# A change to a kernel

A Trainium2 kernel in raw Bass. Each change is traced through the code before it is run; then its result is given, and at the end why.

## The inputs

From the reference program:

~~~python
D_MODEL = 2048
BATCH = 1
SEQ = 256
DEPTH = 2
N_EVEN = (DEPTH + 1) // 2
N_ODD = DEPTH // 2
H_A = 8
DA = 64
W_A_QK = H_A * 2 * DA
W_A_V = H_A * 2 * DA
Q_BLOCK = 128
H_B = 8
DK_B = 128
DV_B = 128
W_B = H_B * DK_B
CHUNK = 64
AB_SIZES = (W_A_QK, W_A_QK, W_A_V, W_B, H_B * DV_B, H_B * DV_B, W_B, W_B)
AB_IN = sum(AB_SIZES)
AB_MIX = W_A_V + H_B * DV_B
CONV_W = 3
D_FF = 4 * D_MODEL
EPS = 1e-6
kernel_name = "hybrid_diffattn_hgrn2_shortconv_encoder"
_drawn_inputs = setup_inputs
def setup_inputs(seed: int = 0) -> dict:
    key = jax.random.key(seed)
    ks = jax.random.split(key, 16)
    nrm = lambda k, shape, scale: jax.random.normal(k, shape, jnp.float32) * scale
    return {
        "x": nrm(ks[0], (BATCH, SEQ, D_MODEL), 1.0),
        "mix_norm_g": 1.0 + nrm(ks[1], (DEPTH, D_MODEL), 0.02),
        "mlp_norm_g": 1.0 + nrm(ks[2], (DEPTH, D_MODEL), 0.02),
        "final_norm_g": 1.0 + nrm(ks[3], (D_MODEL,), 0.02),
        "ab_w_in": nrm(ks[4], (N_EVEN, D_MODEL, AB_IN), D_MODEL ** -0.5),
        "ab_w_out": nrm(ks[5], (N_EVEN, AB_MIX, D_MODEL), AB_MIX ** -0.5),
        "diff_lambda": nrm(ks[6], (N_EVEN, 4, DA), 0.1),
        "diff_subln_g": 1.0 + nrm(ks[7], (N_EVEN, 2 * DA), 0.02),
        "hgrn_lb": nrm(ks[8], (2, DEPTH + 1, W_B), 0.1),
        "hgrn_norm_g": 1.0 + nrm(ks[9], (N_EVEN, H_B * DV_B), 0.02),
        "conv_w_in": nrm(ks[10], (N_ODD, D_MODEL, 3 * D_MODEL), D_MODEL ** -0.5),
        "conv_w": nrm(ks[11], (N_ODD, CONV_W, D_MODEL), CONV_W ** -0.5),
        "conv_w_out": nrm(ks[12], (N_ODD, D_MODEL, D_MODEL), D_MODEL ** -0.5),
        "mlp_w_up": nrm(ks[13], (DEPTH, D_MODEL, D_FF), D_MODEL ** -0.5),
        "mlp_w_down": nrm(ks[14], (DEPTH, D_FF, D_MODEL), D_FF ** -0.5),
    }
def setup_inputs(seed=0):
    import zlib
    import numpy as np
    out = dict(_drawn_inputs(seed))
    spreads = {}
    factors = {}
    for name, (base, spread) in spreads.items():
        noise = np.random.default_rng([zlib.crc32(name.encode()), seed]).standard_normal(out[name].shape)
        drawn = base * np.exp(spread * noise) if base else spread * noise
        out[name] = __import__('jax').numpy.asarray(drawn.astype(out[name].dtype))
    for name, factor in factors.items():
        out[name] = (out[name] * factor).astype(out[name].dtype)
    return out
~~~

## The kernel

This version passes the check below. Parts that the changes do not touch are left out, as marked.

~~~python
from contextlib import ExitStack
import concourse.bass as bass
import numpy as np
from concourse import mybir
F32 = mybir.dt.float32
F32R = mybir.dt.float32r
U32 = mybir.dt.uint32
ALU = mybir.AluOpType
ACT = mybir.ActivationFunctionType
AX_X = mybir.AxisListType.X
P = 128
T = 256
NT = T // P
# ... lines 14 to 17 left out
HEADS = 8
# ... lines 19 to 22 left out
HALVES = 4
LEVELS = [1, 2, 4, 8, 16, 32, 64, 128]
PROJ_AT = 0
OUT_AT = PROJ_AT + HEADS * 8
# ... lines 27 to 33 left out
STAGE_ROUNDS = [ROUNDS, CONV_ROUNDS, ROUNDS]
# ... lines 35 to 45 left out
STAGE_AT = [MLP0_AT, CONV_AT, MLP1_AT]
PAIR_L0 = HEADS + CB // 2
# ... lines 48 to 56 left out
OUT_HALVES = [(0, hd) for hd in range(6)] + [(1, hd) for hd in range(6)] + [
    (0, 6), (1, 6), (0, 7), (1, 7)] + [(cb, hd) for cb in (2, 3) for hd in range(HEADS)]
MIX_AT = {1: 1, 3: 2, 7: 3, 11: 4, 14: 5, 16: 6}
# ... lines 60 to 65 stand in the diff
    def at(self, name, n):
        return n * len(self.names) + (self.names.index(name) + 1)
def buffer_of(r, block):
    return (1 - r + {"B11": 0, "B12": 1, "B22": 2, "B21": 1}[block]) % 3
def loads_before(st, r, block):
    order = [(k, q, b) for k in range(3) for q in range(1, STAGE_ROUNDS[k])
             for b in ("B11", "B12", "B22", "B21")]
    at = order.index((st, r, block))
    return sum(buffer_of(q, b) == buffer_of(r, block) for _, q, b in order[:at])
def build(nc, x, mix_norm_g, mlp_norm_g, final_norm_g, ab_w_in, ab_w_out, diff_lambda, diff_subln_g,
          hgrn_lb, hgrn_norm_g, conv_w_in, conv_w, conv_w_out, mlp_w_up, mlp_w_down, out):
    with ExitStack() as ctx:
# ... lines 78 to 81 left out
        def sem(name):
            return ctx.enter_context(nc.semaphore(name))
        raw = sb("raw", [P, 8, 4, 512])
        w_hi = sb("w_hi", [P, HALVES, 2, 512], F32R)
        w_lo = sb("w_lo", [P, HALVES, 2, 512], F32R)
# ... lines 87 to 97 left out
        ident = sb("ident", [P, P])
# ... lines 99 to 108 left out
        def carve(flat, at, pattern=None, **sizes):
# ... lines 110 to 128 left out
        on = carve(in_raw, 6912, "p (a b) -> p a b", n=512, a=4)
# ... lines 130 to 170 left out
        M = [m01[:, 0], m01[:, 1], m23[:, 0], m23[:, 1]]
        BANK = {"P1": M[0], "P6": M[0], "P7": M[1], "P4": M[1], "P5": M[2], "P3": M[2], "P2": M[2]}
        def chunks(banks):
            return banks[:].rearrange("p a (b t) -> p (a b) t", t=T)
        landed = [sem(f"landed{i}") for i in range(RAW)]
        first_half = sem("first_half")
# ... lines 177 to 182 stand in the diff
        const_pool = sem("const_pool")
        rows_T = sem("rows_T")
# ... lines 185 to 189 left out
        norm_lo = [sem(f"norm_lo{i}") for i in range(4)]
# ... lines 191 to 198 left out
        copied = Steps(sem("copied"), ["P1", "C22", "C12", "C21"])
# ... lines 200 to 255 left out
        def count(scale, const, base, step, i):
            if isinstance(i, int):
                return scale * (base + step * i) + const
            return i * (scale * step) + (scale * base + const)
# ... lines 260 to 264 left out
            return base - sum(STAGE_SLOTS[:max(st - 1, 0)]) + PLAIN * max(st - 1, 0)
        def raw_at(base):
# ... lines 267 to 280 stand in the diff
            each, before = (64, 0) if base < MLP0_AT else (16, 48 * (MLP0_AT // RAW))
            uses = ring_at(base) // RAW + 1
            if raw_at(base) == 0:
                before -= 32
            return i * (each * step // RAW) + (each * uses + before)
        def split_hi(eng, base, step, i, ks=(0, 1)):
            if base >= TOTAL:
                return
            slot = raw_at(base)
            if base == 0:
                eng.wait_ge(first_half, 32)
            elif 0 in ks:
                eng.wait_ge(landed[slot], landed_at(base, step, i))
            for k in ks:
                if base == 0 and k == 1:
                    eng.wait_ge(landed[0], landed_at(0, 0, 0))
                ring = (2 * base + k) % HALVES
                if 2 * base + k >= HALVES:
                    eng.wait_ge(w_used, count(2, k + 1 - HALVES, base, step, i))
                nc.scalar.activation(w_hi[:, ring], raw[:, raw_slot(base), 2 * k:2 * k + 2], ACT.Copy
                                     ).then_inc(hi_ready, 1)
        def split_lo(eng, base, step, i, ks=(0, 1)):
            if base >= TOTAL:
                return
            slot = raw_slot(base)
            for k in ks:
                ring = (2 * base + k) % HALVES
                eng.wait_ge(hi_ready, count(2, k + 1, base, step, i))
                nc.vector.tensor_tensor(w_lo[:, ring], raw[:, slot, 2 * k:2 * k + 2],
                                        w_hi[:, ring].bitcast(F32), ALU.subtract
                                        ).then_inc(lo_ready, 1)
        def x_at(tile, kt, tt):
            return tile[:, tt, kt]
        def y_at(tile, kt, tt):
            return tile[:, kt, tt * P:(tt + 1) * P]
# ... lines 316 to 333 stand in the diff
        def slot_of(st, r, name):
            first = STAGE_AT[st] + PLAIN + (r - 1) * ROUND_SLOTS
# ... lines 336 to 383 left out
        def hi_of(eng, entry, src):
            if entry >= HALVES:
                eng.wait_ge(w_used, entry - HALVES + 1)
            nc.scalar.activation(w_hi[:, entry % HALVES], src, ACT.Copy).then_inc(hi_ready, 1)
        def lo_of(eng, entry, src):
            eng.wait_ge(hi_ready, entry + 1)
            nc.vector.tensor_tensor(w_lo[:, entry % HALVES], src,
                                    w_hi[:, entry % HALVES].bitcast(F32), ALU.subtract
                                    ).then_inc(lo_ready, 1)
# ... lines 393 to 397 left out
        def _(sp):
            def head_columns(c, j, at):
                return lambda q: ab_in[:, 4 * j + q, 4 * c:4 * c + 4, at, :]
            def parameter_loads():
                for at, n, src in ((G_MLP, 32, mlp_norm_g.rearrange("a (k p) -> (a k) p", p=P)),
# ... lines 403 to 405 left out
                    sp.dma_start(rows_a[at:at + n, :], src).then_inc(rows_in, 16)
                sp.dma_start(rows_b[:, :], hgrn_lb.rearrange("a b (k p) -> (a b k) p", p=P)
                             ).then_inc(rows_in, 16)
                sp.dma_start(lam4[:].rearrange("p a b -> p (a b)"),
# ... lines 410 to 415 stand in the diff
                                 ).then_inc(x_in[p], 16)
                load(sp, p, 0, 0, head_columns(p // 4, p % 4, 0), 4)
                if p == 3:
                    parameter_loads()
            with sp.Fori(0, HEADS - 1) as i:
                for p in range(8):
                    load(sp, 8 + p, 8, i,
                         lambda q: head_columns(p // 4, p % 4, bass.ds(i + 1, 1))(q)
                         .rearrange("p a b n -> p (a b) n"), 4)
            def out_tile(p, q):
                cb, hd = OUT_HALVES[2 * p + q // 2]
                return ab_out[:, hd, q % 2, cb * 512:(cb + 1) * 512]
            for p in range(len(OUT_HALVES) // 2):
                load(sp, OUT_AT + p, 0, 0, lambda q: out_tile(p, q), 4)
            def stage(st):
                at, last = STAGE_AT[st], STAGE_ROUNDS[st]
# ... lines 432 to 440 left out
                def load_block(r, block, free):
# ... lines 442 to 445 left out
                    for k in range(2):
                        if free is not None:
                            sp.wait_ge(lo_ready, 2 * (free + k) + 2)
                        elif block == "B22":
                            sp.wait_ge(s_low, 4 * st + 2 * k + 2)
                        sp.dma_start(blocks[buf][:, k], first[:, kt + 4 * k:kt + 4 * k + 4, col:col + 512]
                                     ).then_inc(landed_b[buf][k], 16)
                def load_down(r, m):
                    for k in range(2):
                        n = d_at(st, r, m, k)
                        if r == 1 and m < 2 and st == 0:
                            sp.wait_ge(s_low, 4 * st + 2 * m + k + 1)
                        elif r == 1 and m < 2:
                            sp.wait_ge(lo_ready, 2 * (at + 6 + m) + k + 1)
                        else:
                            two = (r, m - 2) if m > 1 else (r - 1, m + 6)
                            sp.wait_ge(lo_ready, 2 * slot_of(st, two[0], f"D{two[1]}") + k + 1)
                        if st != CONV:
                            kt, col = 8 * (r - 1) + 4 * half_of(r, m) + 2 * k, m // 2 * 512
                            src = down[:, kt:kt + 2, col:col + 512]
                        elif r % 2:
                            kt, col = 4 * (m % 4) + 2 * k, 512 * (r - 1 + m // 4)
                            src = cin[:, kt:kt + 2, col:col + 512]
                        else:
                            cb, half = OUT_PRODUCT[m]
                            kt, col = 4 * (r - 2 + half) + 2 * k, 512 * cb
                            src = cout[:, kt:kt + 2, col:col + 512]
                        sp.dma_start(raw_d[:, n % 4], src).then_inc(landed_d[n % 4], 16)
                for p in range(4):
                    load_plain(p)
                if st == 0:
                    sp.wait_ge(mix_dve.sem, mix_dve.at("lo", HEADS - 1))
# ... lines 478 to 503 left out
                if st == 2:
                    sp.wait_ge(lo_ready, 2 * slot_of(st, ROUNDS - 1, "P2") + 4)
# ... lines 506 to 511 left out
            for tt in range(NT):
                for half in range(2):
                    sp.wait_ge(fin_dve, 2 * tt + half + 1)
                    store(sp, tt, half)
            sp.wait_ge(stored, 16 * CB * NT)
        @block.gpsimd
        def _(pool):
            nc.gpsimd.memset(ident[:], 1.0).then_inc(const_pool, 1)
# ... lines 520 to 551 left out
            for d in range(2):
                for lv in range(7):
                    m = LEVELS[lv]
                    part = mask[:, lv].rearrange("p (a b c) -> p a b c", b=2, c=m)[:, :, 1 - d]
                    lo = m * d
# ... lines 557 to 566 left out
            def mix(n):
# ... lines 568 to 584 left out
                def k_level(d, lv):
                    m = LEVELS[lv - 1]
                    if d == 1:
                        src = dst = kin[:, 1]
                    else:
                        src, dst = kin[:, 0] if lv == 1 else lk[:, lv - 2], lk[:, lv - 1]
# ... lines 591 to 596 left out
                def combine(lv):
                    m = LEVELS[lv]
                    dst = kin[:, 0] if lv == 0 else lk[:, lv - 1]
# ... lines 600 to 638 left out
            def stage(st):
                for r in range(1, STAGE_ROUNDS[st]):
                    for name in ("P7", "P6", "P4"):
# ... lines 642 to 648 left out
                        else:
                            last = {"P6": "P5", "P4": "P6"}[name]
                            pool.wait_ge(lo_ready, 2 * (slot_of(st, r, last) + 1) + 2)
# ... lines 652 to 656 left out
            for tt in range(NT):
                mean = meansq[:, tt:tt + 1]
                pool.wait_ge(fin_rstd, 3 * tt + 1)
                nc.gpsimd.tensor_scalar(mean, mean, 1.0 / D, EPS, ALU.mult, ALU.add
                                        ).then_inc(fin_rstd, 1)
# ... lines 662 to 674 stand in the diff
                    kt = 4 * cb + 2 * b + q
                    for tt in range(NT):
                        ins = nc.tensor.transpose(M[b][:, q * T + tt * P:q * T + (tt + 1) * P],
# ... lines 678 to 685 stand in the diff
            nc.tensor.wait_ge(norm_lo[n], 2 * j + 2)
# ... lines 687 to 692 stand in the diff
            def transpose_parameters():
                pe.wait_ge(mix_rows_in, 16)
                pe.wait_ge(rows_in, 16 * ROWS_DMAS)
                pe.wait_ge(par_act, 1)
                nc.tensor.transpose(M[3][:, 0:121], rows_a[0:121, :], ident[0:121, 0:121])
                nc.tensor.transpose(M[3][:, 128:176], rows_b[:, :], ident[0:48, 0:48]
                                    ).then_inc(rows_T, 1)
            def head_product(c, j, base, step, i, n, ks=(0, 1)):
                if j == 0 and 0 in ks and not isinstance(n, int):
                    pe.wait_ge(pair_read[c], n)
                multiply(pe, base, step, i, x_at, xT_hi, xT_lo, 4 * j, pair[c], j == 0 and 0 in ks,
                         j == 3 and 1 in ks, ks)
            def hook(k, n):
# ... lines 706 to 752 left out
                if k == 3:
# ... lines 754 to 756 left out
                    for tile in range(NT):
                        cols = slice(tile * P, (tile + 1) * P)
# ... lines 759 to 775 left out
                if k == 5:
                    pe.wait_ge(mix_act.sem, mix_act.at("aT", n))
                    pe.wait_ge(mix_dve.sem, mix_dve.at("P1", n))
                    for g, rhs in enumerate((proj_a[:, :, 2], proj_b[:, :, 0])):
                        for tt in range(NT):
                            for st in range(NT):
                                lhs = (aT[:, st, tt * P:(tt + 1) * P] if g == 0 else
                                       att[:, st, int(st != tt)])
                                ins = nc.tensor.matmul(
                                    M[0][:, (2 * g + tt) * P:(2 * g + tt + 1) * P], lhs, rhs[:, st],
                                    start=st == 0, stop=st == NT - 1)
                    mark(ins, "oAB")
                if k == 6:
                    pe.wait_ge(mix_dve.sem, mix_dve.at("on", n))
                    for g in range(4):
                        ins = nc.tensor.transpose(M[3][:, g * P:(g + 1) * P], on[:, g], ident[:])
# ... lines 792 to 806 stand in the diff
                for q in range(16):
                    if q in MIX_AT:
# ... lines 809 to 812 left out
                    head_product(p // 4, p % 4, 8 + p, 8, i, i + 1, (q % 2,))
                hook(MIX_AT[16], i)
            for q, (cb, hd) in enumerate(OUT_HALVES):
                if q in LAST_MIX_AT:
                    hook(LAST_MIX_AT[q], HEADS - 1)
                if q == LAST_LEVELS_AT:
                    hook("levels", HEADS - 1)
                if q == 0 or hd >= 6 and cb == 0:
                    pe.wait_ge(mix_dve.sem, mix_dve.at("lo", max(hd, 5)))
                if hd == 0:
                    pe.wait_ge(pair_read[cb % 2], HEADS + cb // 2)
# ... lines 824 to 827 left out
            def stage(st):
                at, norm, last = STAGE_AT[st], st + 1, STAGE_ROUNDS[st]
                before = [PAIR_L0, PAIR_MLP0, PAIR_CONV][st]
                def product(r, name):
# ... lines 832 to 839 left out
                    if name == "P6":
                        pe.wait_ge(copied.sem, copied.at("P1", n))
                    if name == "P3":
                        pe.wait_ge(copied.sem, copied.at("C22", n))
                    if name == "P4":
# ... lines 845 to 847 left out
                    if r == 1 and name in ("P5", "P7", "P6", "P3"):
                        pe.wait_ge(s_low, 4 * st + ("P5", "P7", "P6", "P3").index(name) + 1)
                    more = name in ("P6", "P3", "P4")
                    hi, lo = form(st, name)
                    at_slot = slot_of(st, r, name)
                    for k in range(4):
                        if k == 2 and r == 1 and name == "P1":
                            if st == CONV:
                                conv_turn("u", 0, 1)
# ... lines 857 to 871 stand in the diff
                def down(r, m):
                    cb, half = m // 2, half_of(r, m)
# ... lines 874 to 882 left out
                def last_down():
                    cb = CB - 1
                    pe.wait_ge(pair_read[cb % 2], before + 2 * (ROUNDS - 1) + cb // 2)
                    for tt in range(NT):
                        for n in range(4):
                            m, k = 6 + n // 2, n % 2
                            entry = 2 * slot_of(st, ROUNDS, f"D{m}") + k
                            if tt == 0:
                                pe.wait_ge(lo_ready, entry + 1)
                            for q in range(2):
                                kt = 8 * ((ROUNDS - 1) % 2) + 4 * half_of(ROUNDS, m) + 2 * k + q
                                end = n == 3 and q == 1
# ... lines 895 to 899 left out
                                mm = nc.tensor.matmul(pair[cb % 2][:, tt], y_at(yT_lo, kt, tt),
                                                      w_hi[:, entry % HALVES, q],
                                                      start=False, stop=end)
                            if tt == 0 and n == 3:
                                mm.then_inc(fin_product, 1)
                            if tt == 1:
                                mm.then_inc(w_used, 1)
# ... lines 907 to 917 left out
                def conv_turn(which, n, tt):
# ... lines 919 to 925 left out
                    if which == "u":
                        pe.wait_ge(cv_u, u_made(n, tt))
                        src = u_block(tt)
                    else:
                        pe.wait_ge(cv_b, b_made(n, tt))
                        src = b_block(n, tt)
# ... lines 932 to 969 left out
                if st == CONV:
                    for r in range(1, last):
                        for name in ROUND:
# ... lines 973 to 980 left out
                            if r % 2 and name in ("P3", "D4"):
                                conv_turn("b", r - 1, int(name == "D4"))
                            if r == 2 and name in ("P1", "D0"):
                                conv_turn("b", 1, int(name == "D0"))
                            if name in ("P2", "D6"):
                                conv_turn("u", r, int(name == "P2"))
                    for m in range(8):
                        if m >= 4 and m % 2 == 0:
                            gain_transpose_pe(3, m // 2 - 2)
                        out_product(last, m)
                    return
                for r in range(1, ROUNDS):
                    for name in ROUND:
                        if name[0] == "P":
# ... lines 995 to 1001 stand in the diff
                turn(ROUNDS - 1, "C11")
                for m in range(8):
                    if st == 0 and m >= 4 and m % 2 == 0:
                        gain_transpose_pe(2, m // 2 - 2)
                    if st == 2 and m >= 6:
                        if m == 6:
                            last_down()
                        continue
# ... lines 1010 to 1012 left out
        @block.scalar
# ... lines 1014 to 1021 stand in the diff
                        ins = nc.scalar.activation(
                            xT_hi[:, :, kt], of_tokens(M[b], q), ACT.Copy,
                            scale=gains[:, GAIN_OF[n] + kt:GAIN_OF[n] + kt + 1])
                        if n:
                            ins = nc.scalar.activation(
                                x_pair(n - 1, kt), of_tokens(M[b], q), ACT.Copy,
                                scale=gains[:, GAIN_OF[n] + kt:GAIN_OF[n] + kt + 1])
                    ins.then_inc(norm_hi[n], 1)
# ... lines 1030 to 1046 left out
            def hook(k, n):
# ... lines 1048 to 1072 left out
                if k == 4:
                    eng.wait_ge(mix_pe.sem, mix_pe.at("aT", n))
                    mark(nc.scalar.activation(aT[:], M[0].rearrange("p (a b) -> p a b", a=NT),
                                              ACT.Copy), "aT")
                if k == 5:
                    eng.wait_ge(mix_pe.sem, mix_pe.at("oAB", n))
                    for g in range(4):
                        ins = nc.scalar.activation(on[:, g], M[0][:, g * P:(g + 1) * P], ACT.Square,
                                                   accum_out=osq[:, g:g + 1])
                    mark(ins, "osq")
                if k == 6:
                    eng.wait_ge(mix_pe.sem, mix_pe.at("oT", n))
                    for g, name in enumerate(("hi_a", "hi_b")):
                        mark(nc.scalar.activation(row(yT_hi, n * 2 + g), M[3][:, g * T:(g + 1) * T],
                                                  ACT.Copy, scale=out_gain(g, n)), name)
            eng.wait_ge(rows_T, 1)
# ... lines 1089 to 1099 stand in the diff
                    nc.scalar.activation(gains[:, 32:121], M[3][:, 32:121], ACT.Copy)
                    nc.scalar.activation(lbt[:].rearrange("p a b c -> p (a b c)"),
                                         M[3][:, 128:176], ACT.Copy).then_inc(par_act, 1)
# ... lines 1103 to 1106 left out
                if p in (1, 2):
                    norm_hi_of(0, p + 1)
# ... lines 1109 to 1112 left out
                split_hi(eng, p + 2, 0, 0)
# ... lines 1114 to 1131 left out
            def stage(st):
                at, norm, last = STAGE_AT[st], st + 1, STAGE_ROUNDS[st]
# ... lines 1134 to 1157 left out
                def square(r, c):
                    n = made(st, r, c)
                    if r == 0:
                        src, scale = pair[c[2] == "2"][:, int(c[1] == "2")], 1.0
                        if n % 4 in (3, 0):
                            eng.wait_ge(c_T, n - 2)
                    else:
                        eng.wait_ge(c_made.sem, c_made.at(c, nth(st, r)))
                        src, scale = c_block(st, c), -1.0 if c in ("C12", "C22") else 1.0
                    to = c_block(st, c)
                    nc.scalar.activation(to, src, ACT.Relu, scale=scale).then_inc(c_relu, 1)
# ... lines 1169 to 1216 left out
                for p in range(PLAIN):
# ... lines 1218 to 1239 left out
                    if p == 6:
                        wait_product(eng, at + 5, 0, 0)
                        eng.wait_ge(s_sum, 4 * st + 4)
                        nc.scalar.activation(form(st, "P3")[0], x_12, ACT.Copy).then_inc(s_high, 1)
                if st == CONV:
                    for r in range(1, last):
                        for name in ROUND:
# ... lines 1247 to 1262 left out
                            if name in ("P1", "P5", "P6"):
                                copy(r, {"P1": "P1", "P5": "C22", "P6": "C12"}[name])
# ... lines 1265 to 1267 left out
                    for m in range(8):
                        if m == 1:
                            y_hi(3)
                        if m >= 4 and m % 2 == 0:
                            norm_hi_of(3, m // 2 - 2)
                        split(slot_of(st, last, f"D{m}") + 2)
                    return
                wait_product(eng, at + 7, 0, 0)
                square(0, "C12")
                square(0, "C22")
# ... lines 1278 to 1284 stand in the diff
                        if name == "D4":
                            copy(r, "C21")
                        split(slot + 2)
                        if name == "P1" and r == 1:
# ... lines 1289 to 1291 left out
                        if name in ("P1", "P5", "P6"):
                            copy(r, {"P1": "P1", "P5": "C22", "P6": "C12"}[name])
                        if name in ("D3", "D4", "D5", "D6"):
                            square(r, {"D3": "C22", "D4": "C12", "D5": "C21", "D6": "C11"}[name])
# ... lines 1296 to 1305 left out
            for tt in range(NT):
# ... lines 1307 to 1314 left out
                for half in range(2):
                    eng.wait_ge(fin_act, 2 * tt + half + 1)
# ... lines 1317 to 1324 stand in the diff
                        ins = nc.vector.scalar_tensor_tensor(
                            out=xT_lo[:, :, kt], in0=of_tokens(M[b], q),
                            scalar=gains[:, GAIN_OF[n] + kt:GAIN_OF[n] + kt + 1],
                            in1=xT_hi[:, :, kt].bitcast(F32), op0=ALU.mult, op1=ALU.subtract)
                    ins.then_inc(norm_lo[n], 1)
# ... lines 1330 to 1334 left out
            def add_scaled(cb, factor, *position):
                wait_product(dve, *position)
                cols = slice(cb * 512, (cb + 1) * 512)
# ... lines 1338 to 1345 left out
            def add_block(cb, *position):
                wait_product(dve, *position)
                cols = slice(cb * 512, (cb + 1) * 512)
                for tt in range(NT):
                    ins = nc.vector.tensor_tensor(h[:, tt, cols], pair[cb % 2][:, tt], h[:, tt, cols],
                                                  ALU.add)
                ins.then_inc(pair_read[cb % 2], 1)
# ... lines 1353 to 1478 left out
            step = [0]
            def par(ins):
                step[0] += 1
                ins.then_inc(par_dve, 1)
                dve.wait_ge(par_dve, step[0])
            def parameters_before_exp():
# ... lines 1485 to 1489 left out
                par(nc.vector.tensor_tensor(lbt[:], lbt[:], lbm[:].unsqueeze(2).broadcast_to(
                    [P, 2, 3, HEADS]), ALU.subtract))
            def parameters_after_exp():
# ... lines 1493 to 1499 left out
                par(nc.vector.tensor_tensor(lb_v, lbt[:, :, 0], lbs[:], ALU.mult))
                par(nc.vector.tensor_scalar(one_v, lb_v, -1.0, 1.0, ALU.mult, ALU.add))
# ... lines 1502 to 1512 stand in the diff
                if p == 3:
# ... lines 1514 to 1517 left out
                split_lo(dve, p + 2, 0, 0)
            with dve.Fori(0, HEADS - 1) as i:
                for q in range(16):
                    if q in MIX_AT:
                        hook(MIX_AT[q], i)
                    split_lo(dve, 8 + q // 2 + 2, 8, i, (q % 2,))
                hook(MIX_AT[16], i)
            for q, (cb, hd) in enumerate(OUT_HALVES):
                if q in LAST_MIX_AT:
# ... lines 1527 to 1534 stand in the diff
                x_22, x_21, x_11, x_12 = x_full[st]
                def split(slot, ks=(0, 1)):
                    if slot >= at + STAGE_SLOTS[st]:
                        split_lo(dve, slot, 0, 0, ks)
                        return
                    r, name, second = unit_at(st, slot)
                    if name[0] == "X":
                        split_lo(dve, slot, 0, 0, ks)
                    elif name[0] == "D":
                        for k in ks:
# ... lines 1545 to 1549 left out
                def block_sum(r, name):
                    to, other = SUM_OF[name]
                    a, b = buffer_of(r, to), buffer_of(r, other)
                    for k in range(2):
# ... lines 1554 to 1556 left out
                        if name == "P7":
                            dve.wait_ge(sums.sem, sums.at(f"P5{k}", nth(st, r)))
                        else:
                            use = {"P5": "P1", "P6": "P5", "P4": "P6"}[name]
                            dve.wait_ge(lo_ready, 2 * (slot_of(st, r, use) + k) + 2)
                        nc.vector.tensor_tensor(blocks[a][:, k], blocks[a][:, k], blocks[b][:, k],
                                                ALU.add).then_inc(sums.sem, 1)
                def combine(r, c):
                    n = nth(st, r)
                    wait_product(dve, slot_of(st, r, {"V": "P7", "C22": "P6", "C12": "P3", "C21": "P4",
# ... lines 1567 to 1576 left out
                    if c == "C11":
                        if st != CONV:
                            dve.wait_ge(c_T, made(st, r, "C12"))
                        dve.wait_ge(copied.sem, copied.at("P1", n))
# ... lines 1581 to 1613 left out
                def times_b(n, tt):
                    dve.wait_ge(cv_T, turned("b", n, tt))
                    dve.wait_ge(cv_taps, CONV_TAPS * (n + 1))
                    nc.vector.tensor_tensor(of_half(cT, tt), M[3].rearrange("p (a b) -> p a b", a=4),
                                            of_half(cT, tt), ALU.mult).then_inc(cv_y, 1)
# ... lines 1619 to 1642 left out
                def x_low(k):
                    dve.wait_ge(s_high, 4 * st + k + 1)
                    hi, lo, full = ((s_hi[0], s_lo[0], x_22), (s_hi[2], s_lo[2], x_21),
                                    (s_hi[1], s_lo[1], x_11), form(st, "P3") + (x_12,))[k]
                    nc.vector.tensor_tensor(lo, full, hi.bitcast(F32), ALU.subtract).then_inc(s_low, 1)
                def conv_rounds():
                    nc.vector.tensor_scalar(minus_rstd2[:], rstd2[:, norm], -1.0, None, ALU.mult
                                            ).then_inc(cv_scale, 1)
# ... lines 1651 to 1658 stand in the diff
                                tap(r, 0)
                                tap(r, 1)
# ... lines 1661 to 1665 left out
                                split(slot + 2)
                            if name[0] == "P":
# ... lines 1668 to 1673 stand in the diff
                            if r == 3 and name == "P1":
                                tap(2, 2)
                            if name in ("P7", "P6", "P3", "P4", "P2"):
                                combine(r, {"P7": "V", "P6": "C22", "P3": "C12", "P4": "C21",
                                            "P2": "C11"}[name])
                            if r == 1 and name == "P4":
                                dve.wait_ge(cv_scale, 1)
                            if name in ("P4", "P2"):
                                make_u(r, int(name == "P4"))
                            if r == 2 and name in ("D2", "D3", "D5", "D7"):
                                add_scaled(OUT_PRODUCT[int(name[1])][0], rstd[:, norm], slot, 0, 0)
                    for m in range(8):
                        slot = slot_of(st, last, f"D{m}")
# ... lines 1687 to 1723 left out
                for r in range(1, ROUNDS):
                    for name in ROUND:
                        slot = slot_of(st, r, name)
                        if name == "P1" and r == 1:
# ... lines 1728 to 1732 left out
                        if name[0] == "P":
                            nxt = {"P1": "P5", "P5": "P7", "P7": "P6", "P3": "P4"}.get(name)
# ... lines 1735 to 1741 stand in the diff
                                        "P2": "C11"}[name])
                        if name in ("D4", "D5", "D6"):
                            hidden_lo(r, {"D4": "C22", "D5": "C12", "D6": "C21"}[name])
# ... lines 1745 to 1747 left out
                for m in range(8):
                    if st == 0 and m >= 4 and m % 2 == 0:
                        norm_lo_of(2, m // 2 - 2)
# ... lines 1751 to 1797 left out
~~~

## The check

Each version is built for the chip and then run in the instruction-level simulator with its race detector on. The run must end, and the outputs must be finite and agree with the reference within bounds. A version can fail by a data race, a semaphore race, a deadlock, NaN or inf, wrong values, a read of memory that it has not written, or a refusal by the build. The simulator fills memory that was never written with NaN and refuses most reads of bytes that still belong to an earlier tile.

## Change 1, to the kernel above

~~~diff
--- before.py
+++ after.py
@@ -60,6 +60,7 @@
 LAST_MIX_AT = {1: 1, 3: 2, 6: 3, 10: 4, 11: 5, 13: 6}
 LEVELS_AT, LAST_LEVELS_AT = 8, 7
 COPY_AT = 14
+WARM = (12, 12)
 class Steps:
     def __init__(self, sem, names):
         self.sem, self.names = sem, names
@@ -177,6 +178,7 @@
         hi_ready = sem("hi_ready")
         lo_ready = sem("lo_ready")
         w_used = sem("w_used")
+        x_first = sem("x_first")
         x_in = [sem(f"x_in{i}") for i in range(CB)]
         mix_rows_in, rows_in = sem("mix_rows_in"), sem("rows_in")
         lam_in = sem("lam_in")
@@ -267,14 +269,14 @@
             return ring_at(base) % RAW
         def raw_slot(base):
             return raw_at(base) if base < CONV_AT else (0, 1, 6, 7)[raw_at(base)]
-        def load(sp, base, step, i, src, pieces=1):
+        def load(sp, base, step, i, src, pieces=1, of_them=None):
             slot = raw_at(base)
             if base >= RAW:
                 sp.wait_ge(lo_ready, count(2, 2 - 2 * RAW, base, step, i))
             if pieces == 1:
                 sp.dma_start(raw[:, raw_slot(base)], src).then_inc(landed[slot], 16)
                 return
-            for q in range(pieces):
+            for q in of_them or range(pieces):
                 sp.dma_start(raw[:, slot, q], src(q)).then_inc(
                     first_half if isinstance(base, int) and base == 0 and q < 2 else landed[slot], 16)
         def landed_at(base, step, i):
@@ -316,18 +318,21 @@
         def multiply(eng, base, step, i, at, hi, lo, kt0, dst, first, last, ks=(0, 1)):
             for k in ks:
                 ring = (2 * base + k) % HALVES
-                eng.wait_ge(lo_ready, count(2, k + 1, base, step, i))
+                eng.wait_ge(hi_ready, count(2, k + 1, base, step, i))
                 for q in range(2):
                     kt = kt0 + 2 * k + q
                     begin = first and k == ks[0] and q == 0
-                    end = last and k == ks[-1] and q == 1
                     for tt in range(NT):
                         nc.tensor.matmul(dst[:, tt], at(hi, kt, tt), w_hi[:, ring, q],
                                          start=begin, stop=False)
-                        nc.tensor.matmul(dst[:, tt], at(hi, kt, tt), w_lo[:, ring, q],
+                        nc.tensor.matmul(dst[:, tt], at(lo, kt, tt), w_hi[:, ring, q],
                                          start=False, stop=False)
-                        mm = nc.tensor.matmul(dst[:, tt], at(lo, kt, tt), w_hi[:, ring, q],
-                                              start=False, stop=end)
+                eng.wait_ge(lo_ready, count(2, k + 1, base, step, i))
+                for q in range(2):
+                    end = last and k == ks[-1] and q == 1
+                    for tt in range(NT):
+                        mm = nc.tensor.matmul(dst[:, tt], at(hi, kt0 + 2 * k + q, tt),
+                                              w_lo[:, ring, q], start=False, stop=end)
                 mm.then_inc(w_used, 1)
         def wait_product(eng, base, step, i, k=1):
             eng.wait_ge(w_used, count(2, k + 1, base, step, i))
@@ -410,6 +415,13 @@
                              diff_lambda[0].rearrange("(o a) b -> o (a b)", o=1)
                              .broadcast_to([P, 4 * DA])).then_inc(lam_in, 16)
             for p in range(8):
+                if p == 0:
+                    for k in range(2):
+                        cols = slice(256 * k, 256 * k + 256)
+                        sp.dma_start(h[:, :, cols], x[0].rearrange("(t p) n -> p t n", p=P)[:, :, cols]
+                                     ).then_inc([x_first, x_in[0]][k], 16)
+                        load(sp, 0, 0, 0, head_columns(0, 0, 0), 4, (2 * k, 2 * k + 1))
+                    continue
                 if p < CB:
                     sp.dma_start(h[:, :, p * 512:(p + 1) * 512],
                                  x[0].rearrange("(t p) n -> p t n", p=P)[:, :, p * 512:(p + 1) * 512]
@@ -662,13 +674,13 @@
                 pool.wait_ge(fin_rstd, 3 * tt + 2)
                 nc.gpsimd.tensor_tensor(rstd[:, 4, tt:tt + 1], mean, minus_half[:, 0:1], ALU.pow
                                         ).then_inc(fin_rstd, 1)
-        def gain_transpose_pe(n, cb):
+        def gain_transpose_pe(n, cb, bs=(0, 1)):
             if n == 0:
-                nc.tensor.wait_ge(x_in[cb], 16)
+                nc.tensor.wait_ge(x_first if bs == (0,) else x_in[cb], 16)
             else:
                 last = {1: PAIR_L0, 2: PAIR_MLP0, 3: PAIR_CONV}[n]
                 nc.tensor.wait_ge(pair_read[cb % 2], last - 1 + cb // 2)
-            for b in range(2):
+            for b in bs:
                 if cb:
                     nc.tensor.wait_ge(norm_lo[n], 2 * (cb - 1) + b + 1)
                 for q in range(2):
@@ -678,8 +690,6 @@
                                                   h[:, tt, kt * P:(kt + 1) * P], ident[:])
                 ins.then_inc(norm_T[n], 1)
         def before_slot(n, j):
-            if n == 0 and j == 0:
-                gain_transpose_pe(0, 0)
             if j:
                 if j < 3:
                     gain_transpose_pe(n, j + 1)
@@ -687,6 +697,8 @@
         @block.tensor
         def _(pe):
             pe.wait_ge(const_pool, 2)
+            for _ in range(WARM[0]):
+                nc.tensor.transpose(M[2][:, 0:P], ident[:], ident[:])
             pe.wait_ge(mix_rows_in, 16)
             nc.tensor.transpose(M[3][:, 256:288], rows_a[G_MIX:G_MIX + 32, :], ident[0:32, 0:32]
                                 ).then_inc(rows_T, 1)
@@ -792,15 +804,21 @@
                     mark(ins, "oT")
             for c in range(2):
                 for j in range(4):
+                    if (c, j) == (0, 0):
+                        gain_transpose_pe(0, 0, (0,))
+                        for _ in range(WARM[1]):
+                            nc.tensor.transpose(M[2][:, 0:P], ident[:], ident[:])
+                        gain_transpose_pe(0, 0, (1,))
+                        pe.wait_ge(norm_lo[0], 1)
+                        head_product(c, j, 0, 0, 0, 0, (0,))
+                        gain_transpose_pe(0, 1)
+                        pe.wait_ge(norm_lo[0], 2)
+                        head_product(c, j, 0, 0, 0, 0, (1,))
+                        continue
                     if c == 0:
                         before_slot(0, j)
                     if (c, j) == (0, 3):
                         transpose_parameters()
-                    if (c, j) == (0, 0):
-                        head_product(c, j, 0, 0, 0, 0, (0,))
-                        gain_transpose_pe(0, 1)
-                        head_product(c, j, 0, 0, 0, 0, (1,))
-                        continue
                     head_product(c, j, 4 * c + j, 0, 0, 0)
             pe.wait_ge(par_act, 2)
             with pe.Fori(0, HEADS - 1) as i:
@@ -857,15 +875,18 @@
                             else:
                                 turn(0, "C12")
                         ring = (2 * at_slot + k) % HALVES
-                        pe.wait_ge(lo_ready, 2 * at_slot + k + 1)
+                        pe.wait_ge(hi_ready, 2 * at_slot + k + 1)
                         for q in range(2):
                             kt = 2 * k + q
                             nc.tensor.matmul(BANK[name], hi[:, kt], w_hi[:, ring, q],
                                              start=kt == 0 and not more, stop=False,
                                              skip_group_check=more)
-                            nc.tensor.matmul(BANK[name], hi[:, kt], w_lo[:, ring, q],
+                            nc.tensor.matmul(BANK[name], lo[:, kt], w_hi[:, ring, q],
                                              start=False, stop=False, skip_group_check=more)
-                            mm = nc.tensor.matmul(BANK[name], lo[:, kt], w_hi[:, ring, q],
+                        pe.wait_ge(lo_ready, 2 * at_slot + k + 1)
+                        for q in range(2):
+                            kt = 2 * k + q
+                            mm = nc.tensor.matmul(BANK[name], hi[:, kt], w_lo[:, ring, q],
                                                   start=False, stop=kt == 7,
                                                   skip_group_check=more)
                         mm.then_inc(w_used, 1)
@@ -995,7 +1016,7 @@
                             product(r, name)
                         else:
                             down(r, int(name[1]))
-                        if name == "P1":
+                        if name == ("D0" if r == 1 else "P1"):
                             turn(r - 1, "C22" if r == 1 else "C11")
                         if name in ("P3", "P4", "P2"):
                             turn(r, {"P3": "C22", "P4": "C12", "P2": "C21"}[name])
@@ -1014,8 +1035,8 @@
         def _(eng):
             eng.dma_start(rows_a[G_MIX:G_MIX + 32, :], mix_norm_g.rearrange("a (k p) -> (a k) p", p=P)
                           ).then_inc(mix_rows_in, 16)
-            def norm_hi_of(n, cb):
-                for b in range(2):
+            def norm_hi_of(n, cb, bs=(0, 1)):
+                for b in bs:
                     eng.wait_ge(norm_T[n], 2 * cb + b + 1)
                     for q in range(2):
                         kt = 4 * cb + 2 * b + q
@@ -1089,11 +1110,11 @@
             nc.scalar.activation(gains[:, G_MIX:G_MIX + 32], M[3][:, 256:288], ACT.Copy
                                  ).then_inc(par_act, 1)
             eng.wait_ge(par_act, 1)
-            norm_hi_of(0, 0)
-            for n in range(2):
-                split_hi(eng, n, 0, 0)
-                if n == 0:
-                    norm_hi_of(0, 1)
+            for b in range(2):
+                norm_hi_of(0, 0, (b,))
+                split_hi(eng, 0, 0, 0, (b,))
+            norm_hi_of(0, 1)
+            split_hi(eng, 1, 0, 0)
             for p in range(8):
                 if p == 3:
                     eng.wait_ge(rows_T, 2)
@@ -1278,7 +1299,7 @@
                 for r in range(1, ROUNDS):
                     for name in ROUND:
                         slot = slot_of(st, r, name)
-                        if name == "D0":
+                        if name == ("P5" if r == 1 else "D0"):
                             hidden_hi(r - 1, "C22" if r == 1 else "C11")
                         if name in ("D4", "D5", "D6"):
                             hidden_hi(r, {"D4": "C22", "D5": "C12", "D6": "C21"}[name])
@@ -1317,8 +1338,8 @@
                     store(eng, tt, 2 + half)
         @block.vector
         def _(dve):
-            def norm_lo_of(n, cb):
-                for b in range(2):
+            def norm_lo_of(n, cb, bs=(0, 1)):
+                for b in bs:
                     dve.wait_ge(norm_hi[n], 2 * cb + b + 1)
                     for q in range(2):
                         kt = 4 * cb + 2 * b + q
@@ -1502,11 +1523,11 @@
                 par(nc.vector.tensor_scalar(gains[:, G_SUB:G_SUB + 1], gains[:, G_SUB:G_SUB + 1],
                                             1.0 - LAM_INIT, None, ALU.mult))
                 assert step[0] == PAR_LB
-            norm_lo_of(0, 0)
-            for n in range(2):
-                split_lo(dve, n, 0, 0)
-                if n == 0:
-                    norm_lo_of(0, 1)
+            for b in range(2):
+                norm_lo_of(0, 0, (b,))
+                split_lo(dve, 0, 0, 0, (b,))
+            norm_lo_of(0, 1)
+            split_lo(dve, 1, 0, 0)
             for p in range(8):
                 if p in (1, 2):
                     norm_lo_of(0, p + 1)
@@ -1527,8 +1548,10 @@
                     hook(LAST_MIX_AT[q], HEADS - 1)
                 if q in (28, 30):
                     norm_lo_of(1, q // 2 - 14)
+                if q == 14:
+                    add_block(cb, OUT_AT + q // 2, 0, 0, q % 2)
                 split_lo(dve, OUT_AT + q // 2 + 2, 0, 0, (q % 2,))
-                if hd == HEADS - 1:
+                if hd == HEADS - 1 and q != 14:
                     add_block(cb, OUT_AT + q // 2, 0, 0, q % 2)
             def stage(st):
                 at, norm, last = STAGE_AT[st], st + 1, STAGE_ROUNDS[st]
@@ -1651,8 +1674,8 @@
                     for r in range(1, last):
                         for name in ROUND:
                             slot = slot_of(st, r, name)
-                            if name in (("D0", "P5") if r == 2 else ("D4", "P4")):
-                                times_b(r - 1, int(name[0] == "P"))
+                            if name == ("P5" if r == 2 else "P4"):
+                                times_b(r - 1, 1)
                             if name == ("D1" if r == 2 else "D5"):
                                 y_lo(r - 1)
                             if name == "D7":
@@ -1668,6 +1691,8 @@
                                 nxt = {"P1": "P5", "P5": "P7", "P7": "P6", "P3": "P4"}.get(name)
                                 if nxt:
                                     block_sum(r, nxt)
+                                if name == ("P1" if r == 2 else "P3"):
+                                    times_b(r - 1, 0)
                                 split(slot + 3)
                             if r == 1 and name in ("D0", "P5", "D1"):
                                 tap(0, ("D0", "P5", "D1").index(name))
@@ -1735,7 +1760,7 @@
                             if nxt:
                                 block_sum(r, nxt)
                             split(slot + 3)
-                        if name == "P1":
+                        if name == ("D0" if r == 1 else "P1"):
                             hidden_lo(r - 1, "C22" if r == 1 else "C11")
                         if name in ("P7", "P6", "P3", "P4", "P2"):
                             combine(r, {"P7": "V", "P6": "C22", "P3": "C12", "P4": "C21",
~~~

### Trace

1. Hunks in order.
 - `WARM = (12, 12)`, and a new semaphore `x_first`.
 - `load` gains `of_them`.
 - `multiply` now waits `hi_ready`, issues hi·w_hi and lo·w_hi, then waits `lo_ready` and issues hi·w_lo.
 - SP, p=0: x block 0 goes in two 256-column DMAs (`x_first`, `x_in[0]`), each followed by two weight pieces.
 - `gain_transpose_pe` gains `bs`; `before_slot` loses its (0,0) call.
 - PE: warm transposes into `M[2]`, and a new start for (c,j)=(0,0).
 - `product`: same regrouping as `multiply`.
 - Round 1 of the MLP stages: PE `turn` of C22 moves from P1 to D0, ACT `hidden_hi` from D0 to P5, DVE `hidden_lo` from P1 to D0.
 - ACT and DVE prologues alternate by b.
 - DVE: `add_block` at q=14 goes before `split_lo`; conv `times_b(r-1, 0)` moves up to P1 (r=2) or P3.

2. SP loads. Calls with `(0, 1)` and `(2, 3)` cover q=0..3 once. q<2 give `first_half` 32; q=2,3 give `landed[0]` 32. `landed_at(0,0,0)` is 64·1+0−32 = 32, and `split_hi` waits `first_half` 32. The `continue` skips only p=0, so p==3 still calls `parameter_loads()`. Counts agree.

3. Who reads `h` columns 0–255 knowing only `x_in[0]`? PE waits `x_first if bs == (0,) else x_in[cb]`: b=0 reads kt 0,1 (columns 0–255) and b=1 reads kt 2,3 (256–511). After ACT passes `norm_T[0]`≥1, or DVE passes `norm_hi[0]`≥1, both are behind PE's `x_first` wait. An early read of `h` in unprinted Pool lines cannot be decided; the printed readers close.

4. Prologue by hand.
 - PE transposes b=0 to `M[0]` (norm_T=1), warms `M[2]`, transposes b=1 to `M[1]` (norm_T=2), then waits norm_lo 1.
 - ACT: norm_hi b0, split entry 0 (hi_ready 1), norm_hi b1, split entry 1 (hi_ready 2), then norm_T 3 and 4.
 - DVE: norm_lo 1, lo_ready 1, norm_lo 2, lo_ready 2, then norm_hi 3.
 - PE product k=0 reads kt 0,1: norm_lo 1 covers both xT_hi (DVE waited `norm_hi`) and xT_lo.
 - Transpose (0,1) refills `M[0]` after norm_lo≥1 and `M[1]` after ≥2, so both readers are done. Then k=1 reads kt 2,3 after norm_lo 2.
 No wait points backward, so there is no cycle. `split_hi(…, (1,))` waits first_half again, harmlessly.

5. Warm transposes. `ident` is read after `const_pool`≥2, the same guard as the x transposes. `M[2]` is `m23[:, 0]`, apart from `M[0]`/`M[1]`, which ACT and DVE read then, so these meet no bank collision. Later PE writes to that bank come in order, as the Trainium skill says for matmuls in its TensorE page, and P5 opens the bank with `start=kt == 0 and not more`. Unprinted early use of `M[2]` by ACT or DVE cannot be excluded.

6. Regrouped `multiply`. `begin` holds only for k=ks[0], q=0 and the first matmul of each tt; each `dst[:, tt]` is a separate 512-column target. For ks=(1,), `j == 0 and 0 in ks` is false, so nothing is cleared. `end` is set on the final w_lo matmul for both tt. All three terms for both q and tt appear once. `w_used` still follows the `lo_ready` wait, so ACT cannot overwrite `w_hi` under DVE's subtract, nor DVE overwrite w_lo early. `hi_ready` is incremented only by ACT in the printed lines, in entry order.

7. Did `lo_ready` quietly guard the activation low part, now read earlier?
 - Head products: `before_slot` waits `norm_lo[n], 2 * j + 2`; closes.
 - Out projection: `mix_dve.at("lo", max(hd, 5))` at q=0 covers heads 0–5, and at (0,6), (0,7) covers 6 and 7; closes.
 - `product`: P5, P7, P6, P3 wait `s_low` in round 1, matching `x_low(k)` k=0..3. P1, P2, P4 are the remaining forms and, by the Winograd pattern of the names, use plain x blocks, whose norm_lo waits belong to the plain products.
 - `down`: the waits are in left-out lines. For r>1, though, DVE did `split(slot + 3)` at P1 before `hidden_lo(r - 1, "C11")`, so a `lo_ready` of that split never implied this low part; an explicit wait is therefore likely in the left-out lines.
 - `out_product` is not printed.

8. `product` flags: first kt=0 matmul starts the group, the stop comes at kt=7 in the second loop, on k=3, q=1. Accumulating onto earlier bits for `more` is unchanged. Closes.

9. Moved C22 turn in round 1: could D0 need C22? Entry e needs `w_used` e−3, so slot s needs slot s−2 finished. DVE at P1 runs `split(slot + 3)`, whose hi ACT makes only after PE finished slot P1+1. Slots seem to run P1, D0, P5, D1 (the tap order D0, P5, D1 agrees). Before the change `hidden_lo(0,"C22")` stood after that split. D0 likely does not use C22, though `down`'s waits are left out.
 New order: PE D0, turn, P5, D1. ACT at D0 splits slot+2, then at P5 runs `hidden_hi`. DVE at D0 runs `hidden_lo` before P5's work. PE's P5 weights were split before the turn is needed, and D1 follows all three. Turn order C12, then C22 is kept, so `c_T` positions stay. No cycle.

10. `add_block` at q=14, which is (0,7): it waits `w_used` ≥ 2·71+1 = 143. PE needs lo of entry 142 (made at q=10) and mix "lo" of head 7, from `LAST_MIX_AT` 13, already issued on DVE. The delayed split is entry 146, whose hi itself waits `w_used` 143. No cycle, and the exclusion `q != 14` prevents a second add.

11. `times_b(r-1, 0)`: PE turns b half 0 after P3 (odd r) or P1 (r=2), and half 1 after D4 or D0, still matched by `times_b(r-1, 1)` at P4/P5. Could the earlier wait block what PE needs? Only `split(slot + 3)` and, at P3, `combine(r, "C12")` moved behind it. The printed wait of the b turn is on `cv_b`, so the turn likely depends on neither. For taps: n=0 at r=1 D0, P5, D1; n=2 finishes at r=3 P1, before P3. For n=1, `tap(1, 2)` appears nowhere in the printed lines after the P branch; since the old D0 position already needed the count, it lies before the new place. `times_b` 0 still precedes 1, so `cv_y` order holds.

12. No printed line yields a fault. The riskiest new access is PE's read of the low activations before `lo_ready`; printed `norm_lo`, mix "lo" and `s_low` waits close most of it, with `down` and `out_product` resting on unprinted waits. The forecast is a pass.

Verdict before the run: it passes the check (chance of passing: 80 in 100).

### Result

The version passed the check. It also gave the right result on a Trainium2 chip.

## Why change 1 passed

A near version failed with a semaphore race:

~~~text
SemaphoreRace: PE (I-1836) waits for semaphore $108 x_in0 >= 16, which can be met by SP (I-52) (incremented it to 16) and also by SP (I-55) (incremented it to 32): on hardware the wait may pass after either.
~~~

From that version to this one:

~~~diff
--- before.py
+++ after.py
@@ -179,4 +179,5 @@
         lo_ready = sem("lo_ready")
         w_used = sem("w_used")
+        x_first = sem("x_first")
         x_in = [sem(f"x_in{i}") for i in range(CB)]
         mix_rows_in, rows_in = sem("mix_rows_in"), sem("rows_in")
@@ -419,5 +420,5 @@
                         cols = slice(256 * k, 256 * k + 256)
                         sp.dma_start(h[:, :, cols], x[0].rearrange("(t p) n -> p t n", p=P)[:, :, cols]
-                                     ).then_inc(x_in[0], 16)
+                                     ).then_inc([x_first, x_in[0]][k], 16)
                         load(sp, 0, 0, 0, head_columns(0, 0, 0), 4, (2 * k, 2 * k + 1))
                     continue
@@ -676,5 +677,5 @@
         def gain_transpose_pe(n, cb, bs=(0, 1)):
             if n == 0:
-                nc.tensor.wait_ge(x_in[cb], 16 if cb else 16 * (bs[-1] + 1))
+                nc.tensor.wait_ge(x_first if bs == (0,) else x_in[cb], 16)
             else:
                 last = {1: PAIR_L0, 2: PAIR_MLP0, 3: PAIR_CONV}[n]
~~~

The start of change 1 could break most easily where x block 0 is split into two DMAs while PE transposes the first 256 columns before the second half has landed. The line that keeps it right is `.then_inc([x_first, x_in[0]][k], 16)`, matched by `wait_ge(x_first if bs == (0,) else x_in[cb], 16)`: each wait is met by one DMA, and 16 is that DMA's full count.

In the near version both DMAs raised `x_in[0]`, and the `b=0` call waited for 16 of an eventual 32. The message names that wait, by PE, and two SP increments, to 16 and to 32, likely the two x DMAs.

The rule is in the message (a wait that different increments can meet) and in the Trainium skill's DMA page. Two DMAs in flight on one semaphore can fill the count together, each SDMA engine adding 1, so `>= 16` does not prove that the first half landed. On a chip PE could then transpose stale `h`; not run.

`first_half` also takes two DMAs, but its printed wait is for the full 32, which only both together reach.

The trace in hindsight. Steps 2 and 3 decided it: 32 for `first_half`, 32 for `landed[0]`, and `x_first` paired with columns 0–255. Step 3 tested who reads `h`, yet did not ask whether one wait could be met by two DMAs, which is what `x_first` prevents.



Recounted and right: 143 for `add_block` at q=14, entries 142 and 146.

Step 7 guessed that `down` has an explicit wait and that P1, P2, P4 use plain x blocks. Steps 9 and 11 rested on the left-out order of a round, and step 5 on unprinted uses of `M[2]`. The simulator pass settles these doubts for the checker; the chip run shows a right result.

To carry over. When one load is split into two DMAs so that a consumer can start on the first, check that its wait is on a semaphore no other in-flight DMA raises, or is for the full total of all that raise it, or that each increment it does not count is ordered after the wait or after the increments it counts.
